# A change to a kernel

A Trainium2 kernel in Tile. Each change is traced through the code before it is run; then its result is given, and at the end why.

## The inputs

From the reference program:

~~~python
D_MODEL = 1024
BATCH = 1
SEQ = 1024
DEPTH = 2
HEAD_DIM = 64
RWKV_DIM = D_MODEL // 2
RWKV_HEADS = RWKV_DIM // HEAD_DIM
ATT_Q_HEADS = (D_MODEL - RWKV_DIM) // HEAD_DIM
ATT_KV_HEADS = 2
ATT_GROUP = ATT_Q_HEADS // ATT_KV_HEADS
ATT_DIM = ATT_Q_HEADS * HEAD_DIM
KV_DIM = ATT_KV_HEADS * HEAD_DIM
LORA_W = 64
LORA_A = 64
LORA_G = 128
SHIFT_DIM = 3 * RWKV_DIM + LORA_W + LORA_A + LORA_G
IN_DIM = SHIFT_DIM + ATT_DIM + 2 * KV_DIM
WINDOW = 128
BLOCK = 128
CONV_WIDTH = 31
D_FF = 4 * D_MODEL
RMS_EPS = 1e-6
LN_EPS = 1e-5
GN_EPS = 64e-5
N_EVEN = (DEPTH + 1) // 2
N_ODD = DEPTH // 2
kernel_name = 'hybrid_rwkv7_swa_sink_conformer_conv'
_first_inputs = setup_inputs
_narrow_inputs = setup_inputs
~~~

The reference program's inputs, by name, type and shape:

~~~text
x: float32 [1, 1024, 1024]
norm_mix_g: float32 [2, 1024]
norm_ffn_g: float32 [2, 1024]
final_norm_g: float32 [1024]
hy_w_in: float32 [1, 1024, 2560]
hy_mu: float32 [1, 1792]
hy_w0: float32 [1, 512]
hy_w_up: float32 [1, 64, 512]
hy_a0: float32 [1, 512]
hy_a_up: float32 [1, 64, 512]
hy_g_up: float32 [1, 128, 512]
hy_k_k: float32 [1, 8, 64]
hy_k_a: float32 [1, 8, 64]
hy_r_k: float32 [1, 8, 64]
hy_gn_g: float32 [1, 8, 64]
hy_gn_b: float32 [1, 8, 64]
hy_sinks: float32 [1, 8]
hy_w_out: float32 [1, 1024, 1024]
cv_pw1_w: float32 [1, 1024, 2048]
cv_pw1_b: float32 [1, 2048]
cv_dw_w: float32 [1, 31, 1024]
cv_dw_b: float32 [1, 1024]
cv_ln_g: float32 [1, 1024]
cv_ln_b: float32 [1, 1024]
cv_pw2_w: float32 [1, 1024, 1024]
cv_pw2_b: float32 [1, 1024]
mlp_w1: float32 [2, 1024, 4096]
mlp_w2: float32 [2, 4096, 1024]
~~~

## The kernel

This version passes the check below. Parts that the changes do not touch are left out, as marked.

~~~python
import math
from contextlib import ExitStack
import concourse.bass as bass
import concourse.tile as tile
from concourse import mybir
from concourse.masks import make_identity
from concourse._compat import with_exitstack
F32 = mybir.dt.float32
F32R = mybir.dt.float32r
I32 = mybir.dt.int32
AF = mybir.ActivationFunctionType
ALU = mybir.AluOpType
AX = mybir.AxisListType
PSUM = bass.MemoryType.PSUM
DRAM = bass.MemoryType.DRAM
P = 128
D = 1024
S = 1024
H = 512
NK = D // P
# ... lines 21 to 26 stand in the diff
    def tile(self, shape, dt, name):
        pool, tag = self.slots[self.i % len(self.slots)]
        self.i += 1
        return pool.tile(shape, dt, name=name, tag=tag, bufs=1)
class Net:
    def __init__(self, ctx, tc, A, out):
        self.ctx, self.tc, self.nc, self.A, self.out = ctx, tc, tc.nc, A, out
        self.nlo = 0
        self.open = []
    def pool(self, name, bufs=1, space=None, side=None):
        kw = {}
        if space is not None:
            kw["space"] = space
        if side is not None:
            kw["side"] = side
        cm = self.tc.tile_pool(name=name, bufs=bufs, **kw)
        pool = cm.__enter__()
        self.open.append(cm)
        return cm, pool
    def close(self, cm=None):
        if cm is None:
            cm = self.open[-1]
        self.open.remove(cm)
# ... lines 50 to 58 stand in the diff
        nc.vector.memset(ones, 1.0)
        blk = self.blk = cp.tile([P, P], F32, name="blk")
        nc.vector.memset(blk, 0.0)
        nc.vector.memset(blk[0:64, 0:64], 1.0)
        nc.vector.memset(blk[64:128, 64:128], 1.0)
        eps = self.eps = cp.tile([P, 4], F32, name="eps")
        nc.vector.memset(eps[:, 0:1], 1e-6)
        nc.vector.memset(eps[:, 1:2], 1e-5)
        nc.vector.memset(eps[:, 2:3], 64e-5)
        nc.vector.memset(eps[:, 3:4], 0.0)
        rst = self.rst = ca.tile([P, H], F32, name="rst")
        nc.vector.memset(rst, 1.0)
        nc.vector.memset(rst.rearrange("p (c t) -> p c t", t=64)[:, :, 0:1], 0.0)
        m2 = self.m2 = ca.tile([P, 2, 64], F32, name="m2")
        nc.gpsimd.memset(m2, 1.0)
        for q in range(2):
            sl = slice(64 * q, 64 * q + 64)
# ... lines 76 to 90 left out
        bd = self.bd = ca.tile([P, 4], F32, name="bd")
# ... lines 92 to 111 left out
        rows = []
# ... lines 113 to 120 left out
        add("a0", A["hy_a0"][0].rearrange("(n p) -> n p", p=P), 4)
        for n, s in (("kk", "hy_k_k"), ("ka", "hy_k_a"), ("rk", "hy_r_k"), ("gg", "hy_gn_g"), ("gb", "hy_gn_b")):
            add(n, A[s][0].rearrange("(n h) k -> n (h k)", h=2), 4)
        add("b1", A["cv_pw1_b"][0].rearrange("(n p) -> n p", p=P), 16)
        add("b2", A["cv_pw2_b"][0].rearrange("(n p) -> n p", p=P), 8)
        add("db", A["cv_dw_b"][0].rearrange("(n p) -> n p", p=P), 8)
        add("lg", A["cv_ln_g"][0].rearrange("(n p) -> n p", p=P), 8)
        add("lb", A["cv_ln_b"][0].rearrange("(n p) -> n p", p=P), 8)
        for j in range(NTAP):
            add(f"dw{j}", A["cv_dw_w"][0, j].rearrange("(n p) -> n p", p=P), 8)
        groups, cur, n = [], [], 0
        for r in rows:
            if n + r[2] > P:
                groups.append((cur, n))
                cur, n = [], 0
            cur.append(r)
            n += r[2]
# ... lines 138 to 147 stand in the diff
                name, ap, m = g[i]
                self.col[name] = off + o
                if name.startswith("dw"):
                    j0 = int(name[2:])
                    k = i
                    while k + 1 < len(g):
# ... lines 154 to 184 stand in the diff
        self.scar = ca.tile([P, 4, 64], F32, name="scar")
        self.kcar = ca.tile([P, 2, P], F32, name="kcar")
        self.vcar = ca.tile([P, P], F32, name="vcar")
        self.carry = ca.tile([P, 14], F32, name="carry")
    def pv(self, name, i, n=1):
        c = self.col[name] + i
        return self.par[:, c:c + n]
    def lo(self, out, x, hi, dve=None):
        self.nlo += 1
        eng = self.nc.gpsimd if (self.nlo % 3 == 0 if dve is None else not dve) else self.nc.vector
        eng.tensor_tensor(out=out, in0=x, in1=hi.bitcast(F32), op=ALU.subtract)
    def weight(self, ap, a, b):
# ... lines 197 to 199 left out
        hi = self.whi.tile([P, a, b], F32R, "whi")
        nc.scalar.copy(out=hi, in_=raw)
        lo = self.wlo.tile([P, a, b], F32R, "wlo")
        self.lo(lo, raw, hi)
        return hi, lo
    def mm3(self, ps, whi, wlo, xhi, xlo, start, stop):
        mm = self.nc.tensor.matmul
        mm(ps, lhsT=whi, rhs=xhi, start=start, stop=False)
        mm(ps, lhsT=whi, rhs=xlo, start=False, stop=False)
        mm(ps, lhsT=wlo, rhs=xhi, start=False, stop=stop)
    def mmps(self):
        return self.mp.tile([P, H], F32, name="mm", tag="mm")
    def scps(self, tag):
        return self.sp.tile([P, H], F32, name=tag, tag=tag)
    def hpair(self, w):
        pool = self.hp[w]
        hh = pool.tile([P, NK, H], F32R, name="hh", tag="hh")
# ... lines 217 to 252 stand in the diff
        accs = []
        for par in range(2):
            eng = nc.vector
            acc = prev = None
            for x in xs[4 * par:4 * par + 4]:
                if sq:
                    if k == "l":
                        t = self.tp2.tile([P, H], F32, name="lt", tag="lt")
                    else:
                        t = self.ntp.tile([P, H], F32, name="sqt", tag=self.nt)
                    nc.scalar.activation(out=t, in_=x, func=AF.Square)
# ... lines 264 to 267 left out
                elif acc is None:
                    acc = pool.tile([P, H], F32, name="acc", tag=f"nacc{par}", bufs=1)
# ... lines 270 to 275 left out
        ps = self.scps("sc1") if self.lnp is None else self.lnp.tile([P, H], F32, name="ln" + k, tag="ln" + k)
        nc.tensor.matmul(ps, lhsT=self.ones, rhs=tot, start=True, stop=True)
        return ps
    def rstd(self, ps, eps, pool, k="n"):
# ... lines 280 to 287 left out
    def norm_(self, xs, gname, w):
# ... lines 289 to 291 left out
        his, los = self.hpair(w)
        for c in range(NK):
            t = self.ntp.tile([P, H], F32, name="nt", tag=self.nt)
            nc.vector.scalar_tensor_tensor(out=t, in0=xs[c], scalar=self.pv(gname, c), in1=r, op0=ALU.mult, op1=ALU.mult)
            nc.scalar.copy(out=his[c], in_=t)
            self.lo(los[c], t, his[c])
        return his, los
    def w_in_tile(self, hf, j, hs):
        his, los = hs
        w = self.A["hy_w_in"][0].rearrange("(k p) n -> p k n", p=P)
        whi, wlo = self.weight(w[:, :, j * P:(j + 1) * P], NK, P)
        ps = self.mmps()
        for k in range(NK):
            self.mm3(ps, whi[:, k, :], wlo[:, k, :], his[k], los[k], k == 0, k == NK - 1)
        return ps
    def shifted(self, hf, j, ps, tag):
        nc = self.nc
        t = self.ap.tile([P, H + 1], F32, name="sh", tag="sh", bufs=1)
        nc.scalar.activation(out=t[:, 1:H + 1], in_=ps, func=AF.Copy, scale=self.pv("mu", j))
        if hf == 0:
            nc.vector.memset(t[:, 0:1], 0.0)
# ... lines 313 to 322 stand in the diff
        nc = self.nc
        mm = nc.tensor.matmul
        tt = nc.vector.tensor_tensor
        gtt = nc.gpsimd.tensor_tensor
        stt = nc.vector.scalar_tensor_tensor
# ... lines 328 to 333 stand in the diff
        ps_w = scps()
        mm(ps_w, lhsT=self.wa[0:64, cs], rhs=la[0:64, :], start=True, stop=True)
        ps_a = scps()
        mm(ps_a, lhsT=self.wa[64:128, cs], rhs=la[64:128, :], start=True, stop=True)
        psg = scps()
        mm(psg, lhsT=self.gup[:, cs], rhs=gl, start=True, stop=True)
        nc.scalar.copy(out=mi, in_=psg)
        tA, tB, tC, tD, tE, tF, tG = (T(x) for x in "ABCDEFG")
        act(out=tA, in_=ps_w, func=AF.Sigmoid, bias=self.pv("w0", p))
        act(out=tC, in_=ps_a, func=AF.Sigmoid, bias=self.pv("a0", p))
        act(out=tD, in_=k, func=AF.Square, scale=self.pv("kk", p))
        ps_s = scps()
        mm(ps_s, lhsT=self.blk, rhs=tD, start=True, stop=True)
        nc.vector.tensor_scalar(out=tD, in0=ps_s, scalar1=1e-24, scalar2=None, op0=ALU.max)
        act(out=tD, in_=tD, func=AF.Sqrt)
        nc.vector.reciprocal(out=tD, in_=tD)
        stt(out=tD, in0=k, scalar=self.pv("kk", p), in1=tD, op0=ALU.mult, op1=ALU.mult)
        nc.vector.tensor_tensor_scan(out=tA, data0=self.rst, data1=tA, initial=0.0, op0=ALU.mult, op1=ALU.add)
        act(out=tB, in_=tA, func=AF.Exp, scale=-CDEC)
        act(out=tA, in_=tA, func=AF.Exp, scale=CDEC)
        pl = T("pl", (P, 8))
        nc.vector.tensor_copy(out=pl, in_=V3(tB)[:, :, 63])
        ar = T("ar", (P, 8, 2, 64))
        stt(out=ar[:, :, 0, 1:64], in0=V3(tD)[:, :, 1:64], scalar=-1.0, in1=V3(tB)[:, :, 0:63], op0=ALU.mult, op1=ALU.mult)
        nc.vector.tensor_scalar(out=ar[:, :, 0, 0:1], in0=V3(tD)[:, :, 0:1], scalar1=-1.0, scalar2=None, op0=ALU.mult)
# ... lines 359 to 375 stand in the diff
            for u in range(4):
                nc.tensor.transpose(out=ps[:, u * P:(u + 1) * P], in_=src[:, u * P:(u + 1) * P], identity=self.ident)
            t = T(nm, (P, 4, 2, 64))
            nc.scalar.copy(out=t.rearrange("p u h k -> p (u h k)"), in_=ps)
            tms.append(t)
        vt, bt, kt = tms
        aq, bq = T("aq", (P, 4, 2, 64)), T("bq", (P, 4, 2, 64))
        U4 = lambda t: t.rearrange("p (u h t) -> p u h t", h=2, t=64)
        ak, ab = U4(tA), U4(tD)
        for src, low, qq in ((tG, ak, aq), (tF, ab, bq)):
            for hp in range(2):
                hs = slice(64 * hp, 64 * hp + 64)
                ps = scps()
                for u in range(4):
                    for q in range(2):
                        c = 2 * u + q
                        mm(ps[64 * q:64 * q + 64, u * P:(u + 1) * P], lhsT=src[hs, c * 64:(c + 1) * 64],
                           rhs=ar[hs, c, :, :], start=(u == 0), stop=(u == 3), skip_group_check=True)
                psv = ps.rearrange("p (u x t) -> p u x t", x=2, t=64)
                for x, dst in ((0, low), (1, qq)):
                    tt(out=dst[:, :, hp, :], in0=psv[:, :, x, :],
                       in1=self.m2[:, x:x + 1, :].to_broadcast([P, 4, 64]), op=ALU.mult)
        gps = scps()
        gv = U4(gps)
        for u in range(4):
            for h in range(2):
                for q in range(2):
                    qs = slice(64 * q, 64 * q + 64)
                    mm(gv[qs, u, h, :], lhsT=ak[qs, u, h, :], rhs=vt[qs, u, h, :], start=(u == 0 and h == 0),
# ... lines 405 to 419 stand in the diff
        j3 = xj.rearrange("g (i c) -> g i c", c=16)
        for j in range(15):
            n, m = 15 - j, j + 1
            tt(out=j3[:, 0:n, 0:m], in0=a3[:, j, j + 1:16].unsqueeze(2).to_broadcast([64, n, m]),
# ... lines 424 to 444 stand in the diff
            gtt(out=dst.rearrange("p (g t) -> p g t", t=64), in0=abf,
                in1=self.lv[:, lvl:lvl + 1, :].to_broadcast([P, 8, 64]), op=ALU.mult)
        def prod(lt, rt):
            ps = scps()
            pv = ps.rearrange("p (g t) -> p g t", t=64)
            lv_, rv = lt.rearrange("p (g t) -> p g t", t=64), rt.rearrange("p (g t) -> p g t", t=64)
            for g in range(8):
                for q in range(2):
                    qs = slice(64 * q, 64 * q + 64)
                    mm(pv[qs, g, :], lhsT=lv_[qs, g, :], rhs=rv[qs, g, :], start=(g == 0), stop=(g == 7), skip_group_check=True)
            return ps
        Z = tD
        nc.scalar.copy(out=Z, in_=prod(A16, X))
        px, pt = prod(XT, Z), prod(Z, XT)
        tt(out=X, in0=px, in1=X, op=ALU.add)
        tt(out=XT, in0=pt, in1=XT, op=ALU.add)
        Z = tB
        nc.scalar.copy(out=Z, in_=prod(A32, X))
        tt(out=XT, in0=prod(Z, XT), in1=XT, op=ALU.add)
# ... lines 464 to 472 left out
        for c in range(8):
            u, q = c // 2, c % 2
            qs = slice(64 * q, 64 * q + 64)
            for hp in range(2):
                hs = slice(64 * hp, 64 * hp + 64)
# ... lines 478 to 486 left out
            for hp in range(2):
                hs = slice(64 * hp, 64 * hp + 64)
# ... lines 489 to 494 left out
        for hp in range(2):
            hs = slice(64 * hp, 64 * hp + 64)
# ... lines 497 to 502 left out
        ps = scps()
        pv = U4(ps)
        for u in range(4):
            for h in range(2):
                for q in range(2):
                    qs = slice(64 * q, 64 * q + 64)
# ... lines 509 to 511 left out
        y, ysq = tB, tD
        tt(out=y, in0=ps, in1=tC, op=ALU.add)
        y3, yq3 = (t.rearrange("p (g t) -> p g t", t=64) for t in (y, ysq))
        m8 = T("m8", (P, 3, 8))
        nc.vector.tensor_reduce(out=m8[:, 0, :], in_=y3, axis=AX.X, op=ALU.add)
        nc.vector.tensor_scalar(out=m8[:, 0, :], in0=m8[:, 0, :], scalar1=1.0 / 64, scalar2=None, op0=ALU.mult)
        tt(out=y3, in0=y3, in1=m8[:, 0, :].unsqueeze(2).to_broadcast([P, 8, 64]), op=ALU.subtract)
        act(out=ysq, in_=y, func=AF.Square)
        nc.vector.tensor_reduce(out=m8[:, 1, :], in_=yq3, axis=AX.X, op=ALU.add)
        act(out=m8[:, 1, :], in_=m8[:, 1, :], func=AF.Sqrt, scale=1.0 / 64, bias=self.eps[:, 2:3])
        nc.vector.reciprocal(out=m8[:, 2, :], in_=m8[:, 1, :])
        tt(out=y3, in0=y3, in1=m8[:, 2, :].unsqueeze(2).to_broadcast([P, 8, 64]), op=ALU.mult)
        ps = scps()
# ... lines 525 to 532 stand in the diff
        kv = i // 2
        for u in range(4):
            b = 4 * hf + u
            lo = 128 if b == 0 else 0
            n = 256 - lo
            sc = self.tap.tile([P, 2, 256], F32, name="asc", tag="asc")
            ms = self.tap.tile([P, 5, 2], F32, name="ams", tag="ams")
            for h in range(2):
                hs = slice(64 * h, 64 * h + 64)
                ps = self.scps("at")
                nc.tensor.matmul(ps[:, 0:n], lhsT=qf[hs, u * P:(u + 1) * P],
                                 rhs=self.kd[kv][hs, u * P + lo:u * P + 256], start=True, stop=True)
                head = 2 * i + h
                stt(out=sc[:, h, lo:256], in0=self.rel[:, lo:256], scalar=-8.0 * 2.0 ** -(head + 1), in1=ps[:, 0:n],
                    op0=ALU.mult, op1=ALU.add)
            nc.vector.tensor_reduce(out=ms[:, 0, :], in_=sc[:, :, lo:256], axis=AX.X, op=ALU.max)
            tt(out=ms[:, 0, :], in0=ms[:, 0, :], in1=self.snk8[:, 2 * i:2 * i + 2], op=ALU.max)
            nc.vector.tensor_scalar(out=ms[:, 1, :], in0=ms[:, 0, :], scalar1=-0.125, scalar2=None, op0=ALU.mult)
            for h in range(2):
                act(out=sc[:, h, lo:256], in_=sc[:, h, lo:256], func=AF.Exp, scale=0.125, bias=ms[:, 1, h:h + 1],
                    accum_out=ms[:, 2, h:h + 1])
# ... lines 554 to 557 left out
            for h in range(2):
                nc.vector.tensor_scalar(out=sc[:, h, lo:256], in0=sc[:, h, lo:256], scalar1=ms[:, 4, h:h + 1], scalar2=None,
                                        op0=ALU.mult)
            ps = self.scps("at")
            kbs = range(1, 2) if b == 0 else range(2)
            for h in range(2):
                for kb in kbs:
                    o = (2 * h + kb) * P
                    nc.tensor.transpose(out=ps[:, o:o + P], in_=sc[:, h, kb * P:(kb + 1) * P], identity=self.ident)
            pt = self.tap.tile([P, 2, 256], F32, name="apt", tag="apt")
            nc.scalar.copy(out=pt[:, :, lo:256], in_=ps.rearrange("p (h k) -> p h k", h=2)[:, :, lo:256])
            out = self.scps("at")
            for h in range(2):
                hs = slice(64 * h, 64 * h + 64)
                for kb in kbs:
                    nc.tensor.matmul(out[hs, 0:P], lhsT=self.vd[:, u + kb, kv * 64:kv * 64 + 64],
# ... lines 574 to 656 stand in the diff
            for g in range(2):
                row = self.tp.tile([P, H], F32, name="xrow", tag="rel")
                r0 = hf * H + u * P
                nc.scalar.dma_start(out=row, in_=self.A["x"][0, r0:r0 + P, g * H:(g + 1) * H])
                ps = ps_of()
                for c in range(4):
                    nc.tensor.transpose(out=ps[:, c * P:(c + 1) * P], in_=row[:, c * P:(c + 1) * P], identity=self.ident)
                nc.scalar.copy(out=xt[:, 4 * g:4 * g + 4, u * P:(u + 1) * P], in_=ps.rearrange("p (c t) -> p c t", c=4))
        return [xt[:, c, :] for c in range(NK)]
    def w_out(self, hf, mi, xs, w_):
        nc = self.nc
        his, los = self.hpair(w_)
        for c in range(NK):
            nc.scalar.copy(out=his[c], in_=mi[c])
            self.lo(los[c], mi[c], his[c])
        w = self.A["hy_w_out"][0].rearrange("(k p) n -> p k n", p=P)
        for c in range(NK):
# ... lines 674 to 679 left out
    def mlp(self, layer, halves, blocks, ahead):
# ... lines 681 to 684 left out
        def first(fb, fts):
            hid = hids.setdefault(fb, [([], []) for _ in halves])
            for ft in fts:
                f = fb * 4 + ft
                whi, wlo = self.weight(w1[:, :, f * P:(f + 1) * P], NK, P)
                for hh, (xs, (his, los)) in zip(hid, halves):
# ... lines 691 to 696 left out
                    hi = self.hid.tile([P, H], F32R, "hidh")
                    lo = self.hid.tile([P, H], F32R, "hidl")
# ... lines 699 to 722 left out
    def conv_in(self, hf, hs, us):
        nc = self.nc
        his, los = hs
# ... lines 726 to 753 left out
    def conv_norm_(self, accs, w):
        nc = self.nc
        tp = self.tp2
        ps = self.colsum(accs, False, self.tp, "l")
# ... lines 758 to 762 left out
        his, los = self.hpair(w)
        for c in range(NK):
            a = accs[c]
            nc.vector.scalar_tensor_tensor(out=a, in0=a, scalar=self.pv("lg", c), in1=r, op0=ALU.mult, op1=ALU.mult)
# ... lines 767 to 770 left out
    def conv_out(self, hs, xs):
        nc = self.nc
        his, los = hs
# ... lines 774 to 780 left out
    def final(self, hf, xs):
        nc = self.nc
        gb = self.gfin
        for u in range(4):
            halves = []
            ss = self.tp.tile([P, 6], F32, name="fss", tag="fss", bufs=2)
            for h in range(2):
                ps = self.mmps()
                for c in range(4):
                    nc.tensor.transpose(out=ps[:, c * P:(c + 1) * P], in_=xs[4 * h + c][:, u * P:(u + 1) * P], identity=self.ident)
                junk = self.tp.tile([P, H], F32, name="fj", tag="rel")
                nc.scalar.activation(out=junk, in_=ps, func=AF.Square, accum_out=ss[:, h:h + 1])
                halves.append(ps)
            nc.vector.tensor_tensor(out=ss[:, 2:3], in0=ss[:, 0:1], in1=ss[:, 1:2], op=ALU.add)
            nc.scalar.activation(out=ss[:, 3:4], in_=ss[:, 2:3], func=AF.Sqrt, bias=self.eps[:, 0:1], scale=1.0 / D)
            nc.vector.reciprocal(out=ss[:, 4:5], in_=ss[:, 3:4])
            o = self.fp.tile([P, D], F32, name="fo", tag="fo", bufs=2)
            for h in range(2):
                nc.vector.scalar_tensor_tensor(out=o[:, h * H:(h + 1) * H], in0=halves[h], scalar=ss[:, 4:5],
                                               in1=gb[:, h * H:(h + 1) * H], op0=ALU.mult, op1=ALU.mult)
            r0 = hf * H + u * P
            nc.sync.dma_start(out=self.out[0, r0:r0 + P, :], in_=o)
# ... lines 803 to 809 stand in the diff
        _, wp = self.pool("w", side="left")
        wslots = {n: [(wp, n + str(i)) for i in range(2)] for n in ("wraw", "whi", "wlo")}
        self.wraw, self.whi, self.wlo = (Ring(wslots[n]) for n in ("wraw", "whi", "wlo"))
# ... lines 813 to 833 stand in the diff
        cmt, self.tp = self.pool("tmp", bufs=3, side="left")
        self.nt, self.ntp = "rel", self.tp
# ... lines 836 to 848 stand in the diff
        _, self.lnp = self.pool("lnp", bufs=1, space=PSUM)
        _, self.mp = self.pool("mmb", bufs=4, space=PSUM)
        _, xp1 = self.pool("x1", side="right")
        x1 = xp1.tile([P, NK, H], F32, name="x1")
        _, hp1 = self.pool("h1", bufs=1, side="right")
        self.hp.append(hp1)
        _, wp2 = self.pool("w2", side="right")
        hslots += [(wp2, f"hid{8 + i}") for i in range(4)]
        _, self.tp2 = self.pool("tmp2", bufs=2, side="right")
        self.nt, self.ntp = "nt", self.tp2
        cmu, up = self.pool("u", side="right")
        x1 = self.x_in(1, x1, lambda: self.lnp.tile([P, H], F32, name="lnn", tag="lnn"))
        x1 = self.w_out(1, mi1, x1, 1)
        us = [up.tile([P, NTAP - 1 + H], F32, name="u", tag=f"u{c}", bufs=1) for c in range(NK)]
        self.conv_in(0, self.norm(x0, "nm1", 0), us)
        self.mlp(0, [(x1, self.norm(x1, "nf0", 1))], range(8), 2)
        acc0 = [self.mip.tile([P, H], F32, name="acc", tag="mi") for _ in range(8)]
# ... lines 866 to 881 left out
        _, self.fp = self.pool("fin", bufs=1, side="right")
# ... lines 883 to 905 left out
    shape, dtype = _OUTS[0]
# ... lines 907 to 912 left out
~~~

## The check

Each version is built for the chip and then run in the instruction-level simulator with its race detector on. The run must end, and the outputs must be finite and agree with the reference within bounds. A version can fail by a data race, a semaphore race, a deadlock, NaN or inf, wrong values, a read of memory that it has not written, or a refusal by the build. The simulator fills memory that was never written with NaN and refuses most reads of bytes that still belong to an earlier tile. Tile gives a tile its slot at its first write; tiles of one tag take their slots in the order in which the code first writes them, while other ready work may be reordered; a deadlock over slots is found when the kernel is built. The race detector takes semaphore waits and drains, with what follows from them, as order. Queue order serves between TensorE's matmuls and transposes, except in the row-tile case below; on another engine it does not order a compute instruction's write after an earlier compute instruction's read, whatever the distance. It also counts as data races, when nothing orders them, two engines on one PSUM bank and 32-partition quadrant, reads included; two matmuls from different row tiles of one tiling mode into one bank and quadrant; and two Pool instructions in which different Q7 cores both read or both write the same 16 partitions, the cores being counted from each operand's start partition. A wait on an engine's compute instruction covers its earlier compute instructions. Most reads of SBUF or PSUM bytes last written under another tensor's name are refused, padding included.

## Change 1, to the kernel above

~~~diff
--- before.py
+++ after.py
@@ -21,6 +21,7 @@
 DFF = 4096
 CDEC = math.exp(-0.5)
 NTAP = 31
+BUFS = {"lg": 2, "krv": 8, "pq": 3, "stg": 3}
 class Ring:
     def __init__(self, slots):
         self.slots, self.i = slots, 0
@@ -50,9 +51,7 @@
         cm.__exit__(None, None, None)
     def constants(self):
         nc, A = self.nc, self.A
-        _, cp = self.pool("const", side="left")
-        _, self.mip = self.pool("mi", bufs=8, side="right")
-        self.cma, ca = self.pool("consta", side="right")
+        cp, ca, tp = self.cp, self.ca, self.xr0
         ident = self.ident = cp.tile([P, P], F32, name="ident")
         make_identity(nc, ident)
         ones = self.ones = cp.tile([P, P], F32, name="ones")
@@ -138,10 +137,8 @@
         groups.append((cur, n))
         par = self.par = cp.tile([P, sum(g[1] for g in groups)], F32, name="par")
         off = 0
-        cm, tp = self.pool("ptmp", bufs=2, side="right")
-        cm2, pp = self.pool("ppsum", bufs=2, space=PSUM)
         for g, n in groups:
-            t = tp.tile([P, P], F32, name="ptmp", tag="ptmp")
+            t = tp.tile([P, P], F32, name="ptmp", tag="ptmp", bufs=3)
             o = 0
             i = 0
             while i < len(g):
@@ -154,31 +151,29 @@
                         k += 1
                         self.col[g[k][0]] = off + o + 8 * (k - i)
                     cnt = k - i + 1
-                    nc.scalar.dma_start(out=t[o:o + 8 * cnt, :],
-                                        in_=A["cv_dw_w"][0, j0:j0 + cnt].rearrange("j (n p) -> (j n) p", p=P))
+                    nc.sync.dma_start(out=t[o:o + 8 * cnt, :],
+                                      in_=A["cv_dw_w"][0, j0:j0 + cnt].rearrange("j (n p) -> (j n) p", p=P))
                     o += 8 * cnt
                     i = k + 1
                 else:
-                    nc.scalar.dma_start(out=t[o:o + m, :], in_=ap)
+                    nc.sync.dma_start(out=t[o:o + m, :], in_=ap)
                     o += m
                     i += 1
-            ps = pp.tile([P, P], F32, name="ppsum", tag="ppsum")
+            ps = self.scps("at")
             nc.tensor.transpose(out=ps[:, 0:n], in_=t[0:n, :], identity=ident[0:n, 0:n])
             nc.vector.tensor_copy(out=par[:, off:off + n], in_=ps[:, 0:n])
             off += n
-        self.close(cm2)
-        self.close(cm)
         omu = self.omu = cp.tile([P, 14], F32, name="omu")
         nc.vector.tensor_scalar(out=omu, in0=self.pv("mu", 0, 14), scalar1=-1.0, scalar2=1.0, op0=ALU.mult, op1=ALU.add)
         oka = self.oka = cp.tile([P, 4], F32, name="oka")
         nc.vector.tensor_scalar(out=oka, in0=self.pv("ka", 0, 4), scalar1=-1.0, scalar2=1.0, op0=ALU.mult, op1=ALU.add)
         self.wa = ca.tile([P, 512], F32, name="wa")
-        nc.scalar.dma_start(out=self.wa[0:64, :], in_=A["hy_w_up"][0])
-        nc.scalar.dma_start(out=self.wa[64:128, :], in_=A["hy_a_up"][0])
+        nc.sync.dma_start(out=self.wa[0:64, :], in_=A["hy_w_up"][0])
+        nc.sync.dma_start(out=self.wa[64:128, :], in_=A["hy_a_up"][0])
         self.gup = ca.tile([P, 512], F32, name="gup")
-        nc.scalar.dma_start(out=self.gup, in_=A["hy_g_up"][0])
+        nc.sync.dma_start(out=self.gup, in_=A["hy_g_up"][0])
         snk = ca.tile([P, 8], F32, name="snk")
-        nc.scalar.dma_start(out=snk, in_=A["hy_sinks"][0:1, :].to_broadcast([P, 8]))
+        nc.sync.dma_start(out=snk, in_=A["hy_sinks"][0:1, :].to_broadcast([P, 8]))
         self.snk8 = ca.tile([P, 8], F32, name="snk8")
         nc.vector.tensor_scalar(out=self.snk8, in0=snk, scalar1=8.0, scalar2=None, op0=ALU.mult)
         self.snk = snk
@@ -217,36 +212,57 @@
         hl = pool.tile([P, NK, H], F32R, name="hl", tag="hl")
         self.hcur = hh, hl
         return [hh[:, c, :] for c in range(NK)], [hl[:, c, :] for c in range(NK)]
-    def load_x(self, hf, u, pool, bufs=2, eng=None):
-        t = pool.tile([P, D], F32, name="xrow", tag="xrow", bufs=bufs)
+    def load_x(self, hf, u):
+        t = self.xr0.tile([P, D], F32, name="xrow", tag="xrow", bufs=4)
         r0 = hf * H + u * P
-        (eng or self.nc.scalar).dma_start(out=t, in_=self.A["x"][0, r0:r0 + P, :])
+        self.nc.sync.dma_start(out=t, in_=self.A["x"][0, r0:r0 + P, :])
         return t
-    def norm_first(self, hf, xr, nb):
-        nc = self.nc
-        his, los = self.hpair(0)
-        hh, hl = self.hcur
+    def norm_first(self, hf, rows, dst):
+        nc = self.nc
+        xr = self.xr0
         for u in range(4):
-            t = self.load_x(hf, u, xr, nb, nc.sync if hf == 0 else nc.scalar)
-            ss = xr.tile([P, 4], F32, name="xss", tag="xss", bufs=2)
-            for g in range(2):
-                y = xr.tile([P, H], F32, name="xq", tag="xy", bufs=nb)
-                nc.scalar.activation(out=y, in_=t[:, g * H:(g + 1) * H], func=AF.Square, accum_out=ss[:, g:g + 1])
-            nc.vector.tensor_tensor(out=ss[:, 2:3], in0=ss[:, 0:1], in1=ss[:, 1:2], op=ALU.add)
-            nc.scalar.activation(out=ss[:, 2:3], in_=ss[:, 2:3], func=AF.Sqrt, bias=self.eps[:, 0:1], scale=1.0 / D)
+            t = rows[u] if rows else self.load_x(hf, u)
+            ss = xr.tile([P, 4], F32, name="xss", tag="xss", bufs=4)
+            q = xr.tile([P, D], F32, name="xq", tag="xq", bufs=1)
+            nc.scalar.activation(out=q, in_=t, func=AF.Square, accum_out=ss[:, 0:1])
+            nc.scalar.activation(out=ss[:, 2:3], in_=ss[:, 0:1], func=AF.Sqrt, bias=self.eps[:, 0:1], scale=1.0 / D)
             nc.vector.reciprocal(out=ss[:, 3:4], in_=ss[:, 2:3])
             nc.vector.tensor_scalar(out=t, in0=t, scalar1=ss[:, 3:4], scalar2=None, op0=ALU.mult)
             for g in range(2):
-                ps = self.mmps()
+                ps = self.mmps() if g == 0 else self.scps("at")
                 for c in range(4):
                     nc.tensor.transpose(out=ps[:, c * P:(c + 1) * P], in_=t[:, (4 * g + c) * P:(4 * g + c + 1) * P],
                                         identity=self.ident)
-                y = xr.tile([P, 4, P], F32, name="xy", tag="xy", bufs=nb)
+                y = xr.tile([P, 4, P], F32, name="xy", tag="xy", bufs=3)
                 nc.vector.tensor_tensor(out=y, in0=ps.rearrange("p (c t) -> p c t", c=4),
                                         in1=self.pv("nm0", 4 * g, 4).unsqueeze(2).to_broadcast([P, 4, P]), op=ALU.mult)
-                o = slice(4 * g, 4 * g + 4), slice(u * P, (u + 1) * P)
-                nc.scalar.copy(out=hh[:, o[0], o[1]], in_=y)
-                nc.vector.tensor_tensor(out=hl[:, o[0], o[1]], in0=y, in1=hh[:, o[0], o[1]].bitcast(F32), op=ALU.subtract)
+                hi, lo, done = dst(u, g)
+                nc.scalar.copy(out=hi, in_=y)
+                self.lo(lo, y, hi, hf == 1 or g == 0)
+                done()
+    def first_direct(self, rows):
+        his, los = self.hpair(0)
+        hh, hl = self.hcur
+        def dst(u, g):
+            o = slice(4 * g, 4 * g + 4), slice(u * P, (u + 1) * P)
+            return hh[:, o[0], o[1]], hl[:, o[0], o[1]], lambda: None
+        self.norm_first(0, rows, dst)
+        return his, los
+    def first_stored(self):
+        nc = self.nc
+        self.hd = [self.dp.tile([P, NK, H], F32, name=n, tag=n, bufs=1) for n in ("hdh", "hdl")]
+        def dst(u, g):
+            hi, lo = (self.xr0.tile([P, 4, P], F32R, name=n, tag=n, bufs=2) for n in ("xh", "xl"))
+            def done():
+                for t, d in ((hi, self.hd[0]), (lo, self.hd[1])):
+                    nc.sync.dma_start(out=d[:, 4 * g:4 * g + 4, u * P:(u + 1) * P], in_=t.bitcast(F32))
+            return hi, lo, done
+        self.norm_first(1, None, dst)
+    def first_back(self):
+        his, los = self.hpair(0)
+        for t, d in zip(self.hcur, self.hd):
+            for g in range(2):
+                self.nc.gpsimd.dma_start(out=t[:, 4 * g:4 * g + 4, :], in_=d[:, 4 * g:4 * g + 4, :])
         return his, los
     def colsum(self, xs, sq, pool, k="n"):
         nc = self.nc
@@ -313,10 +329,7 @@
             nc.vector.tensor_copy(out=self.carry[:, j:j + 1], in_=t[:, H:H + 1])
         else:
             nc.vector.tensor_copy(out=t[:, 0:1], in_=self.carry[:, j:j + 1])
-        if tag in ("kx", "ky"):
-            o = self.kx.tile([P, H], F32, name=tag, tag=tag)
-        else:
-            o = self.ap.tile([P, H], F32, name=tag, tag=tag, bufs={"lg": 2, "krv": 8}[tag])
+        o = (self.stg if tag == "stg" else self.ap).tile([P, H], F32, name=tag, tag=tag, bufs=BUFS[tag])
         nc.vector.scalar_tensor_tensor(out=o, in0=ps, scalar=self.omu[:, j:j + 1], in1=t[:, 0:H], op0=ALU.mult, op1=ALU.add)
         return o
     def scan(self, hf, p, r, k, v, la, gl, sset, ptag, mi):
@@ -328,6 +341,7 @@
         act = nc.scalar.activation
         scps = lambda: self.scps(ptag)
         V3 = lambda t: t.rearrange("p (c t) -> p c t", t=64)
+        G4 = lambda t: t.rearrange("p (g b c) -> p g b c", b=4, c=16)
         def T(tag, shape=(P, H), dt=F32):
             return sset.tile(list(shape), dt, name=tag, tag=tag)
         cs = slice(p * P, (p + 1) * P)
@@ -359,17 +373,17 @@
         tt(out=ar[:, :, 1, :], in0=V3(r), in1=V3(tB), op=ALU.mult)
         act(out=tE, in_=tC, func=AF.Identity, scale=self.pv("ka", p), bias=self.oka[:, p:p + 1])
         tt(out=tE, in0=tE, in1=k, op=ALU.mult)
-        gtt(out=tC, in0=tC, in1=tD, op=ALU.mult)
+        tt(out=tC, in0=tC, in1=tD, op=ALU.mult)
         stt(out=r, in0=r, scalar=self.pv("rk", p), in1=tE, op0=ALU.mult, op1=ALU.mult)
         ps_b = scps()
         mm(ps_b, lhsT=self.blk, rhs=r, start=True, stop=True)
         tt(out=r, in0=ps_b, in1=v, op=ALU.mult)
         bon = r
         tt(out=tF, in0=tC, in1=tA, op=ALU.mult)
-        gtt(out=tG, in0=tE, in1=tA, op=ALU.mult)
+        tt(out=tG, in0=tE, in1=tA, op=ALU.mult)
         plb = pl.rearrange("p (c o) -> p c o", o=1).to_broadcast([P, 8, 64])
-        gtt(out=V3(tC), in0=V3(tF), in1=plb, op=ALU.mult)
-        gtt(out=V3(tE), in0=V3(tG), in1=plb, op=ALU.mult)
+        tt(out=V3(tC), in0=V3(tF), in1=plb, op=ALU.mult)
+        tt(out=V3(tE), in0=V3(tG), in1=plb, op=ALU.mult)
         tms = []
         for src, nm in ((v, "vt"), (tC, "bt"), (tE, "kt")):
             ps = scps()
@@ -405,15 +419,15 @@
                        stop=(u == 3 and h == 1), skip_group_check=True)
         gz = tG
         nc.scalar.copy(out=gz, in_=gps)
-        d1 = self.dp.tile([8, 16, 8, 64], F32, name="d1", tag="d1" + ptag)
-        nc.sync.dma_start(out=d1.rearrange("b s g t -> (b s) g t"), in_=ab.rearrange("p u h t -> p (u h) t"))
-        at, xi, xt, xj = tC[0:64, 0:256], tC[0:64, 256:512], tE[0:64, 0:256], tE[0:64, 256:512]
-        d1f = d1.rearrange("(q b) s g t -> q b s g t", q=2)
-        for q in range(2):
-            for b in range(4):
-                i0 = (q * 4 + b) * 8
-                nc.sync.dma_start(out=at[i0:i0 + 8, :].rearrange("g (s t) -> g s t", t=16),
-                                  in_=d1f[q, b, :, :, 16 * b:16 * b + 16].rearrange("s g t -> g s t"))
+        ac = T("ac", (P, 8, 16))
+        abv = G4(ab.rearrange("p u h t -> p (u h t)"))
+        nc.vector.tensor_scalar(out=ac, in0=abv[:, :, 0, :], scalar1=self.bd[:, 0:1], scalar2=None, op0=ALU.mult)
+        for b in range(1, 4):
+            stt(out=ac, in0=abv[:, :, b, :], scalar=self.bd[:, b:b + 1], in1=ac, op0=ALU.mult, op1=ALU.add)
+        d1 = self.dp.tile([8, P, 16], F32, name="d1", tag="d1" + ptag)
+        nc.sync.dma_start(out=d1.rearrange("g p t -> p g t"), in_=ac)
+        at, xj, xi, xt = tC[0:64, 0:256], tC[0:64, 256:512], tE[0:64, 0:256], tE[0:64, 256:512]
+        nc.sync.dma_start(out=at, in_=d1.rearrange("g (b s) t -> (g b) (s t)", s=16))
         nc.gpsimd.tensor_copy(out=xi, in_=self.e16)
         x3 = xi.rearrange("g (i c) -> g i c", c=16)
         a3 = at.rearrange("g (s t) -> g s t", t=16)
@@ -424,21 +438,15 @@
                in1=x3[:, j:j + 1, 0:m].to_broadcast([64, n, m]), op=ALU.mult)
             tt(out=x3[:, j + 1:16, 0:m], in0=x3[:, j + 1:16, 0:m], in1=j3[:, 0:n, 0:m], op=ALU.add)
         nc.vector.tensor_copy(out=xt.rearrange("g (c i) -> g c i", i=16), in_=xi.rearrange("g (i c) -> g c i", c=16))
-        ws = []
-        for nm, src in (("x", xi), ("t", xt)):
-            d2 = self.dp.tile([8, 16, 8, 16], F32, name="d2" + nm, tag="d2" + nm + ptag)
-            for b in range(8):
-                nc.sync.dma_start(out=d2[b].rearrange("i g c -> g i c"),
-                                  in_=src[8 * b:8 * b + 8, :].rearrange("g (i c) -> g i c", c=16))
-            cx = T("c" + nm, (P, 8, 16))
-            nc.sync.dma_start(out=cx, in_=d2.rearrange("b i g c -> (b i) g c"))
-            ws.append(cx)
+        d2 = self.dp.tile([2, 64, 256], F32, name="d2", tag="d2" + ptag)
+        nc.sync.dma_start(out=d2.rearrange("n m e -> m n e"), in_=tE[0:64, :].rearrange("m (n e) -> m n e", n=2))
+        cx = T("cx", (P, 16, 16))
+        nc.sync.dma_start(out=cx, in_=d2.rearrange("n (g b) (i c) -> (b i) (n g) c", g=8, c=16))
+        ws = [cx[:, 0:8, :], cx[:, 8:16, :]]
         X, XT = tC, tE
-        bdb = self.bd.rearrange("p (g b o) -> p g b o", g=1, o=1)
-        G4 = lambda t: t.rearrange("p (g b c) -> p g b c", b=4, c=16)
-        for b in range(4):
-            for dst, src in ((X, ws[0]), (XT, ws[1])):
-                gtt(out=G4(dst)[:, :, b, :], in0=src, in1=self.bd[:, b:b + 1].unsqueeze(2).to_broadcast([P, 8, 16]), op=ALU.mult)
+        for dst, src in ((X, ws[0]), (XT, ws[1])):
+            tt(out=G4(dst), in0=src.unsqueeze(2).to_broadcast([P, 8, 4, 16]),
+               in1=self.bd.unsqueeze(1).unsqueeze(3).to_broadcast([P, 8, 4, 16]), op=ALU.mult)
         A16, A32 = tB, tF
         abf = tD.rearrange("p (g t) -> p g t", t=64)
         for lvl, dst in ((0, A16), (1, A32)):
@@ -525,8 +533,8 @@
         for u in range(4):
             nc.tensor.transpose(out=ps[:, u * P:(u + 1) * P], in_=y[:, u * P:(u + 1) * P], identity=self.ident)
         act(out=ysq, in_=ps, func=AF.Identity, scale=self.pv("gg", p), bias=self.pv("gb", p))
-        gtt(out=ysq, in0=ysq, in1=bon, op=ALU.add)
-        gtt(out=mi, in0=mi, in1=ysq, op=ALU.mult)
+        tt(out=ysq, in0=ysq, in1=bon, op=ALU.add)
+        tt(out=mi, in0=mi, in1=ysq, op=ALU.mult)
     def attention(self, hf, i, qf, mi):
         nc = self.nc
         tt, stt, act = nc.vector.tensor_tensor, nc.vector.scalar_tensor_tensor, nc.scalar.activation
@@ -574,83 +582,89 @@
                                      rhs=pt[:, h, kb * P:(kb + 1) * P], start=(kb == kbs[0]), stop=(kb == 1),
                                      skip_group_check=True)
             nc.vector.tensor_copy(out=mi[:, u * P:(u + 1) * P], in_=out[:, 0:P])
-    def mixer_in(self, hf, hs, mi):
-        nc = self.nc
-        act = nc.scalar.activation
-        def rkv(p, tags):
-            j = (4 + p, 8 + p, p)
-            return [self.shifted(hf, j[i], self.w_in_tile(hf, j[i], hs), tags[i]) for i in range(3)]
-        def lora():
-            la = self.shifted(hf, 12, self.w_in_tile(hf, 12, hs), "lg")
-            gl = self.shifted(hf, 13, self.w_in_tile(hf, 13, hs), "lg")
-            act(out=la[0:64, :], in_=la[0:64, :], func=AF.Tanh)
-            act(out=gl, in_=gl, func=AF.Sigmoid)
-            return la, gl
-        def scan(p, kvr, lg):
-            z = p % len(self.sset)
-            k, v, r = kvr
-            self.scan(hf, p, r, k, v, lg[0], lg[1], self.sset[z], f"sc{z}", mi[p])
-        if hf == 0:
-            lg = lora()
-            t = rkv(0, ["krv"] * 3)
-            scan(0, t, lg)
-            t = rkv(1, ["krv"] * 3)
-            scan(1, t, lg)
-            t2 = rkv(2, ["kx"] * 3)
-            t3 = rkv(3, ["kx"] * 3)
-            q = self.att_in(hf, hs)
-            for i in range(4):
-                self.attention(hf, i, q[i], mi[4 + i])
-            scan(2, t2, lg)
-            scan(3, t3, lg)
-        else:
-            t0 = rkv(0, ["krv"] * 3)
-            t1 = rkv(1, ["krv"] * 3)
-            lg = lora()
-            scan(0, t0, lg)
-            t2 = rkv(2, ["krv", "krv", "ky"])
-            t3 = rkv(3, ["ky", "krv", "ky"])
-            scan(1, t1, lg)
-            q = self.att_in(hf, hs)
-            scan(2, t2, lg)
-            scan(3, t3, lg)
-            for i in range(4):
-                self.attention(hf, i, q[i], mi[4 + i])
-    def att_in(self, hf, hs):
-        nc = self.nc
-        ps = self.w_in_tile(hf, 18, hs)
-        kd = [self.ap.tile([P, 640], F32, name=f"kd{i}", tag=f"kd{i}", bufs=1) for i in range(2)]
-        if hf == 1:
-            for i in range(2):
+    def put(self, j, t):
+        d = self.dp.tile([P, H], F32, name=f"p{j}", tag=f"p{j}", bufs=1)
+        self.nc.sync.dma_start(out=d, in_=t)
+        self.kept[j] = d
+    def get(self, j, tag):
+        t = self.ap.tile([P, H], F32, name=tag, tag=tag, bufs=BUFS[tag])
+        self.nc.sync.dma_start(out=t, in_=self.kept[j])
+        return t
+    def proj(self, hf, hs, j, keep=False):
+        tag = "stg" if keep else "lg" if j in (12, 13) else "krv"
+        t = self.shifted(hf, j, self.w_in_tile(hf, j, hs), tag)
+        if j == 12:
+            self.nc.scalar.activation(out=t[0:64, :], in_=t[0:64, :], func=AF.Tanh)
+        elif j == 13:
+            self.nc.scalar.activation(out=t, in_=t, func=AF.Sigmoid)
+        if keep:
+            self.put(j, t)
+        return t
+    def proj_att(self, hf, hs, j):
+        ps = self.w_in_tile(hf, j, hs)
+        t = self.stg.tile([P, H], F32, name="stg", tag="stg", bufs=BUFS["stg"])
+        self.nc.scalar.copy(out=t, in_=ps)
+        self.put(j, t)
+    def one_scan(self, hf, p, kvr, lg):
+        z = p % len(self.sset)
+        k, v, r = kvr
+        self.scan(hf, p, r, k, v, lg[0], lg[1], self.sset[z], f"sc{z}", self.mi[hf][p])
+    def att_in(self, hf):
+        nc = self.nc
+        kd = self.kd = [self.ap.tile([P, 640], F32, name=f"kd{i}", tag=f"kd{i}", bufs=1) for i in range(2)]
+        for i in range(2):
+            if hf == 1:
                 nc.gpsimd.tensor_copy(out=kd[i][:, 0:128], in_=self.kcar[:, i, :])
-        self.kd = kd
-        for i in range(2):
-            own, oth = slice(64 * i, 64 * i + 64), slice(64 * (1 - i), 64 * (1 - i) + 64)
-            nc.scalar.copy(out=kd[i][own, 128:640], in_=ps[own, :])
-            nc.sync.dma_start(out=kd[i][oth, 128:640], in_=kd[i][own, 128:640])
+            for z in range(2):
+                nc.sync.dma_start(out=kd[i][64 * z:64 * z + 64, 128:640], in_=self.kept[18][64 * i:64 * i + 64, :])
             if hf == 0:
                 nc.gpsimd.tensor_copy(out=self.kcar[:, i, :], in_=kd[i][:, 512:640])
-        ps = self.w_in_tile(hf, 19, hs)
-        vf = self.ap.tile([P, H], F32, name="vf", tag="krv", bufs=8)
-        nc.scalar.copy(out=vf, in_=ps)
-        vd = self.ap.tile([P, 5, P], F32, name="vd", tag="vd", bufs=1)
+        vf = self.get(19, "pq")
+        vd = self.vd = self.ap.tile([P, 5, P], F32, name="vd", tag="vd", bufs=1)
         if hf == 1:
             nc.gpsimd.tensor_copy(out=vd[:, 0, :], in_=self.vcar)
-        self.vd = vd
         pst = self.scps("at")
         for u in range(4):
             nc.tensor.transpose(out=pst[:, u * P:(u + 1) * P], in_=vf[:, u * P:(u + 1) * P], identity=self.ident)
         nc.scalar.copy(out=vd[:, 1:5, :].rearrange("p u k -> p (u k)"), in_=pst)
         if hf == 0:
             nc.gpsimd.tensor_copy(out=self.vcar, in_=vd[:, 4, :])
-        q = []
+    def att(self, hf):
+        self.att_in(hf)
         for i in range(4):
-            ps = self.w_in_tile(hf, 14 + i, hs)
-            tag, n = ("pq", 3) if i < 3 else ("krv", 8)
-            qf = self.ap.tile([P, H], F32, name="q" + tag, tag=tag, bufs=n)
-            nc.scalar.copy(out=qf, in_=ps)
-            q.append(qf)
-        return q
+            self.attention(hf, i, self.get(14 + i, "pq"), self.mi[hf][4 + i])
+    def rkv(self, p):
+        return 4 + p, 8 + p, p
+    def mixer0(self, hs):
+        lg = [self.proj(0, hs, j) for j in (12, 13)]
+        t0 = [self.proj(0, hs, j) for j in self.rkv(0)]
+        self.one_scan(0, 0, t0, lg)
+        t1 = [self.proj(0, hs, j) for j in self.rkv(1)]
+        self.lg0 = lg
+        return lambda: self.one_scan(0, 1, t1, lg)
+    def mixer0b(self, hs):
+        lg = self.lg0
+        for p in (2, 3):
+            for j in self.rkv(p):
+                self.proj(0, hs, j, True)
+        for j in (18, 19, 14, 15, 16, 17):
+            self.proj_att(0, hs, j)
+        self.att(0)
+        for p in (2, 3):
+            self.one_scan(0, p, [self.get(j, "krv") for j in self.rkv(p)], lg)
+    def proj1(self, hs):
+        for j in (12, 13):
+            self.proj(1, hs, j, True)
+        for p in range(4):
+            for j in self.rkv(p):
+                self.proj(1, hs, j, True)
+        for j in (18, 19, 14, 15, 16, 17):
+            self.proj_att(1, hs, j)
+    def mixer1(self):
+        lg = [self.get(j, "lg") for j in (12, 13)]
+        for p in range(4):
+            self.one_scan(1, p, [self.get(j, "krv") for j in self.rkv(p)], lg)
+        self.att(1)
     def x_in(self, hf, xt, ps_of):
         nc = self.nc
         for u in range(4):
@@ -803,7 +817,10 @@
     def run(self):
         nc = self.nc
         self.lnp = None
-        self.constants()
+        self.kept = {}
+        _, self.cp = self.pool("const", side="left")
+        _, self.mip = self.pool("mi", bufs=8, side="right")
+        self.cma, self.ca = self.pool("consta", side="right")
         cmmp, self.mp = self.pool("mm", bufs=2, space=PSUM)
         cmsp, self.sp = self.pool("sc", bufs=2, space=PSUM)
         _, self.dp = self.pool("dram", bufs=2, space=DRAM)
@@ -813,21 +830,26 @@
         _, hp0 = self.pool("h", bufs=1, side="left")
         self.hp = [hp0]
         cmap, self.ap = self.pool("ap", side="right")
-        cmtap, self.tap = self.pool("tap", bufs=1, side="right")
+        cmtap, self.tap = self.pool("tap", bufs=2, side="right")
         cms0, s0 = self.pool("s0", side="right")
-        cmxr, xr = self.pool("xr", side="left")
-        cms1, xr0 = self.pool("xr0", side="left")
-        h0 = self.norm_first(0, xr0, 3)
-        self.close(cms1)
-        cmkx, self.kx = self.pool("kx", bufs=6, side="left")
+        cmst, self.stg = self.pool("stg", side="left")
+        cmx, self.xr0 = self.pool("xr0", side="left")
+        rows = [self.load_x(0, u) for u in range(4)]
+        self.constants()
+        h0 = self.first_direct(rows)
+        mi0 = [self.mip.tile([P, H], F32, name="mi", tag="mi") for _ in range(8)]
+        self.mi = [mi0]
+        self.sset = [s0]
+        scan1 = self.mixer0(h0)
+        self.first_stored()
+        self.close(cmx)
         cms1, s1 = self.pool("s1", side="left")
         self.sset = [s0, s1]
-        mi0 = [self.mip.tile([P, H], F32, name="mi", tag="mi") for _ in range(8)]
-        self.mixer_in(0, h0, mi0)
-        h1 = self.norm_first(1, xr, 1)
+        scan1()
+        self.mixer0b(h0)
+        self.proj1(self.first_back())
         self.close(cms1)
-        self.close(cmkx)
-        self.close(cmxr)
+        self.close(cmst)
         self.sset = [s0]
         _, self.xp = self.pool("x0", side="left")
         x0 = self.xp.tile([P, NK, H], F32, name="x0")
@@ -836,13 +858,12 @@
         _, hidp = self.pool("hid", side="left")
         hslots = [(hidp, f"hid{i}") for i in range(8)]
         self.hid = Ring(hslots)
-        cmky, self.kx = self.pool("ky", bufs=3, side="left")
         mi1 = [self.mip.tile([P, H], F32, name="mi", tag="mi") for _ in range(8)]
-        self.mixer_in(1, h1, mi1)
+        self.mi.append(mi1)
+        self.mixer1()
         x0 = self.x_in(0, x0, lambda: self.scps("sc1"))
         x0 = self.w_out(0, mi0, x0, 0)
         self.mlp(0, [(x0, self.norm(x0, "nf0", 0))], range(8), 0)
-        self.close(cmky)
         for cm in (cms0, cmtap, cmap, self.cma):
             self.close(cm)
         self.close(cmsp)
~~~

### Trace

1. Hunks in order.
- `BUFS` gives buffer counts for `lg`, `krv`, `pq` and `stg`.
- `constants` takes pools `cp`, `ca` and `xr0`. `ptmp` gets 3 slots, its transposes go to PSUM tag `at`, and its DMAs go to sync.
- `norm_first` is rewritten around a `dst` callback, with `first_direct`, `first_stored` (DRAM `hdh`, `hdl`) and `first_back` (gpsimd DMA).
- `shifted` gains the `stg` pool and loses `kx`/`ky`.
- `scan`: several Pool operations become Vector. `ac` is new, `d1` is [8,128,16], `d2` is [2,64,256], `cx` is [128,16,16], and X/XT are built by two 4-D multiplies.
- The mixer becomes `put`/`get` through DRAM tags `p{j}`.
- `run` reorders pools; `tap` has 2 buffers.

2. Pool stack. Left: const, w, h, stg, xr0. `xr0` closes, `s1` opens and closes, then `stg` closes. Right: mi, consta, ap, tap, s0, closed as s0, tap, ap, consta. Both are last-in, first-out.

3. PSUM. `mm` has 2 banks; tags `at`, `sc0` and `sc1` have 2 each, making 8. `ppsum` is gone, and the parameter transpose writes `ps[:, 0:n]`, exactly what `tensor_copy` reads. No ninth bank appears.

4. Does SBUF still fit? Compare phases over the shared part.
- One old phase held `xr` (xrow 4096 + xy 2048 + xss), `kx` 12288 and `s1`. The larger printed scan tags alone give A..G 14336, ar 4096, vt/bt/kt 6144, aq/bq 4096, cx/ct 1024 = 29696. The sum is at least 48128.
- New first phase: stg 6144, xrow 16384, xq 4096, xy 6144, xh/xl 8192, ptmp 1536, tap growth about 4200, and ac 512 in s0. That is about 47200 plus small padding for four xss, so near 47700 at most.
- New second phase: stg 6144 + s1 30208 + 4200 + 512, or about 41000.
- In mixer 1, `ky` (6144) leaves and about 4700 arrives.

Each is below what the passing code held, even before the old padding and the hidden scan tags are counted.

5. Is anything read before it is written? `load_x(0, u)` fills four `xrow` slots, then `constants` writes `ident`, `eps` and `par`, and only then does `first_direct(rows)` use them. With hf=1, `load_x` takes the four slots again after each row's transposes. `ss[:, 0:1]` is the accumulator over all 1024 columns and feeds the Sqrt directly; `ss[:, 1]` is neither written nor read. `hi.bitcast(F32)` works on a tile, as in `weight`.

6. Stored h. For u=0,g=0 the DMA writes `d[:, 0:4, 0:128]`; for u=3,g=1 it writes `d[:, 4:8, 384:512]`. All eight blocks cover hd. `first_back` reads 0:4 and 4:8 whole. Its destination is F32R from F32, a cast; the Trainium skill's DMA page permits casts only when issued from GpSimd, and this is `nc.gpsimd`. The store uses `t.bitcast(F32)` to F32 on sync, so there is no cast. `hh`/`hl` have one slot, and the readers of h0 all precede `first_back` in code.

7. The diagonal gather. Old: `at[(q*4+b)*8+g, s, t]` = ab at partition 64q+16b+s, group g, column 16b+t. New: `ac[p,g,c]` sums `bd[p,b]*ab[p,g,b,c]`. The lines filling `bd` are left out, but its former use multiplied column block b of X by `bd[:, b]`, making a block diagonal, so it is the indicator of (p%64)//16==b. All of `ab` is written by the masked multiplies. `d1` then has strides g 2048, p 16, t 1. "(g b)" with b=8 has strides 2048 and 256, and 8*256=2048, so it merges; "(s t)" is 16,1 and merges. Row is g*8+b: row 0 is g0,b0, row 9 is g1,b1, row 63 is g7,b7. The values agree with the old ones under a row permutation, and `e16` is a per-row start for every row.

8. The way back. `tE[0:64]` holds xi in 0:256 and xt in 256:512, both fully written under tE. `d2` strides: n 16384, g 2048, b 256, i 16, c 1. "(b i)": 16*16=256 merges to 128 partitions. "(n g)": 8*2048=16384 merges to 16. So `cx[b*16+i, n*8+g, c]` is element (i,c) of row g*8+b. The old `src[8*b+g]` held that same block. `ws` slices 0:8 and 8:16 are x and its transpose.

9. Are the 4-D multiplies legal? in0 has free dims 8 (step 16), 4 (step 0), 16 (step 1); in1 has 8 (0), 4 (1), 16 (0). The skill's VectorE operand-state page names three 3-D patterns for this form, and its SBUF page carries partitions in a separate channel count, so three free dims are within it. dst is tC/tE while sources are `cx` and `bd`, so no operand overlaps.

10. Moved scratch: `xj` sits in tC 256:512 beside `at`, and `xi`, `xt` sit in tE. The loop for j=0 reads at, x3 and writes j3 with n=15, m=1; j=7 has n=8, m=8; j=14 has n=1, m=15. Columns are distinct. The transposes of tC and tE into `bt` and `kt` come earlier in code and give tracked reads.

11. Slots: can krv stick? In half 0, t0 and t1 take 6; `get` for p=2 takes 7, 8, 9, the ninth after scan 0 frees one. scan1 precedes it in code. `lg` has two tiles until the last half-0 scan, then two more. `stg` is freed by each `put` DMA. `pq`: vf ends before long and each q ends with its attention.

12. `mi` has 8 slots, yet mi1 is written by `mixer1()` before `w_out(0, mi0)` in code. Does that cycle? mi0's last readers are the copies and `lo` in `w_out`, which need only the `hh`/`hl` slots. Those free when `proj1` finishes reading h1, and no projection remains in `mixer1`. Other ready work may pass the blocked scan, so mi0 frees. In the old code projections were still interleaved; here the dependency is shorter.

13. Attention inputs: `kd[i]` receives `kept[18]` rows 64i..64i+63 in both halves, equal to the former own/other copies. For hf=0, columns 0:128 stay unwritten and b=0 uses `lo = 128`. kcar and vcar are saved after the writes. `carry` column j is written in half 0 for all 14 j before proj1. scan1 uses z=1 after `sset` is two long.

14. Pool neighbours: the added `lo` operations start at partition 0 over all 128, so each core stays on its own partitions. The remaining `gtt` masks do as well.

15. Forecast: no fault is established. The riskiest new access is the `d2` read, closed by the merging strides 8*2048=16384 and 16*16=256; residual risk lies in builder acceptance of the new patterns and in space.

Verdict before the run: it passes the check (chance of passing: 77 in 100).

### Result

The version passed the check.

## Why change 1 passed

A near version was refused by the build:

~~~text
ValueError: only gpsimd can initiate dmas that cast (dtypes that differ, or float32r to float32r), but attempted to cast in_=AP(tensor=Tile(name='hdh_307', shape=VecI64([128, 8, 512]), dtype=dt.float32r, base_partition=0, manual_sbuf_range=None, manual_base_name=None, donated_from=None), offset=0, ap=[[4096, 128], [512, 4], [1, 512]], const_val=None, runtime_checks=(), dep_tracking_offset=None) to out=AP(tensor=Tile(name='hh_3709', shape=VecI64([128, 8, 512]), dtype=dt.float32r, base_partition=0, manual_sbuf_range=None, manual_base_name=None, donated_from=None), offset=0, ap=[[4096, 128], [512, 4], [1, 512]], const_val=None, runtime_checks=(), dep_tracking_offset=None)
[cut]
~~~

From that version to this one (the hunks that bear on the fault; 11 others are left out):

~~~diff
--- before.py
+++ after.py
@@ -251,10 +251,10 @@
     def first_stored(self):
         nc = self.nc
-        self.hd = [self.dp.tile([P, NK, H], F32R, name=n, tag=n, bufs=1) for n in ("hdh", "hdl")]
+        self.hd = [self.dp.tile([P, NK, H], F32, name=n, tag=n, bufs=1) for n in ("hdh", "hdl")]
         def dst(u, g):
             hi, lo = (self.xr0.tile([P, 4, P], F32R, name=n, tag=n, bufs=2) for n in ("xh", "xl"))
             def done():
                 for t, d in ((hi, self.hd[0]), (lo, self.hd[1])):
-                    nc.gpsimd.dma_start(out=d[:, 4 * g:4 * g + 4, u * P:(u + 1) * P], in_=t)
+                    nc.sync.dma_start(out=d[:, 4 * g:4 * g + 4, u * P:(u + 1) * P], in_=t.bitcast(F32))
             return hi, lo, done
         self.norm_first(1, None, dst)
@@ -263,5 +263,5 @@
         for t, d in zip(self.hcur, self.hd):
             for g in range(2):
-                self.nc.sync.dma_start(out=t[:, 4 * g:4 * g + 4, :], in_=d[:, 4 * g:4 * g + 4, :])
+                self.nc.gpsimd.dma_start(out=t[:, 4 * g:4 * g + 4, :], in_=d[:, 4 * g:4 * g + 4, :])
         return his, los
     def colsum(self, xs, sq, pool, k="n"):
~~~

The easiest break is the round trip of the second half's normalised input through DRAM. `first_stored` allocates `hdh` and `hdl` as `F32` and stores with `nc.sync.dma_start(... in_=t.bitcast(F32))`, so both sides have one dtype and nothing casts. `first_back` must land in `hh` and `hl`, which `hpair` declares `F32R`. That load is a cast, and it goes out on `self.nc.gpsimd.dma_start`.

The near version held `hd` as `F32R` and loaded it back on `self.nc.sync`. Its message names `hdh_307` as source and `hh_3709` as destination, both float32r, with pattern `[512, 4], [1, 512]`. That is the `4 * g:4 * g + 4` load with g = 0. The rule comes from the message: only gpsimd may start DMAs that cast, float32r to float32r included. The DMA skill page says the same: a float32r source is read as float32, so a float32r destination always casts. Matching names of dtype therefore gave no protection, and the queue of the load decides. The near version's stores were already on `nc.gpsimd`, so the message does not concern them; moving them to sync is legal together with the `F32` tile and the bitcast.

Coverage also holds: eight stores of [128, 4, 128] fill each `hd` tile before its two loads read it.

The trace in hindsight. The forecast was right. Step 6 decided it: it put the cast from `F32` to `F32R` on `nc.gpsimd`, saw the uncast store on sync, and cited the rule the near version broke. The recount agrees: 8 PSUM banks, 48128 bytes for the old phase, 30208 for `s1`, and 2048, 256 and 16384 for the merging strides. Step 7 rested on left-out lines that fill `bd` and `e16`, and step 4 on totals with unseen tiles. The pass settles the doubts of step 15 for the build and simulator: the new patterns and the space are accepted. It also fits step 12, that `mi0` frees without a slot cycle. A chip run is not run.

To carry over. When float32r tiles are spilled to DRAM and reloaded, check the destination dtype of each DMA against its issuing queue: a float32r destination counts as a cast even from a float32r source, and must be issued from gpsimd.
